# Two-layer transformer trunk with sparse attention, dense FFN and mixture of experts

A Trainium2 kernel in Tile, and a series of changes to it. Each change is traced through the code, then its result is given.

The kernel carries 256 tokens of width 1024, in two 128-row blocks of `h`, through a top-k attention, a dense FFN, an attention with compressed and uncompressed branches, and a mixture of eight experts. Weights stream from HBM into `raw` tiles, and `split` turns many of them into a high and a low part, so that `mm3` forms each of those products from three matmuls into PSUM. Vector and scalar instructions evacuate PSUM, apply rope, softmax and gating, and the PE transposes what the next matmul needs. Pools give each tag a fixed number of slots, and the dependencies between tiles order the engines. Generators such as `compressed`, `pick` and `back` interleave the preparation of later work, or the end of earlier work, with the current matmuls.

## The inputs

The reference program's inputs, by name, type and shape:

~~~text
x: float32 [1, 256, 1024]
c: float32 [1, 1024]
positions: int32 [1, 256]
attn_gain: float32 [2, 1024]
ffn_gain: float32 [2, 1024]
w_ada: float32 [2, 1024, 6144]
b_ada: float32 [2, 6144]
a_w_in: float32 [1, 1024, 2120]
a_w_out: float32 [1, 1024, 1024]
b_w_q: float32 [1, 1024, 1072]
b_w_out: float32 [1, 1024, 1024]
kv_gain: float32 [1024]
w_kv_ada: float32 [1024, 2048]
b_kv_ada: float32 [2048]
w_kv: float32 [1024, 1536]
cmp_pe_k: float32 [32, 64]
cmp_w1_k: float32 [2048, 256]
cmp_w2_k: float32 [256, 64]
cmp_pe_v: float32 [32, 64]
cmp_w1_v: float32 [2048, 256]
cmp_w2_v: float32 [256, 64]
ffn_w_gate: float32 [1, 1024, 2816]
ffn_w_up: float32 [1, 1024, 2816]
ffn_w_down: float32 [1, 2816, 1024]
moe_w_router: float32 [1, 1024, 8]
moe_w_gate: float32 [1, 8, 1024, 3584]
moe_w_up: float32 [1, 8, 1024, 3584]
moe_w_down: float32 [1, 8, 3584, 1024]
final_gain: float32 [1024]
~~~

## The kernel

This version passes the check below. Parts that the changes do not touch are left out, as marked.

~~~python
from contextlib import ExitStack
import numpy as np
import concourse.bass as bass
import concourse.tile as tile
from concourse import mybir
from concourse.masks import make_identity
from concourse._compat import with_exitstack
F32 = mybir.dt.float32
F32R = mybir.dt.float32r
BF16 = mybir.dt.bfloat16
I32 = mybir.dt.int32
U32 = mybir.dt.uint32
AF = mybir.ActivationFunctionType
ALU = mybir.AluOpType
AX = mybir.AxisListType
PSUM = bass.MemoryType.PSUM
D = 1024
SEQ = 256
NT = 2
NH = 16
NKV = 4
GRP = 4
HD = 64
IDXH = 8
TOPK = 64
NCMP = 15
DFF = 2816
NE = 8
DFFE = 3584
EPS = 1e-6
NEG = -1e30
SENT = -3e38
INV_FREQ = np.array([
# ... lines 34 to 39 left out
def trunk(ctx: ExitStack, tc: tile.TileContext, I, out, dbg=None):
    nc = tc.nc
    V, S, G, T = nc.vector, nc.scalar, nc.gpsimd, nc.tensor
    dbg = dbg or {}
    def dump(name, ap):
        if name in dbg:
            nc.sync.dma_start(dbg[name], ap)
    const = ctx.enter_context(tc.tile_pool(name="const", bufs=1))
    small = ctx.enter_context(tc.tile_pool(name="small", bufs=3))
    psum = ctx.enter_context(tc.tile_pool(name="ps", bufs=1, space=PSUM))
    hlp = ctx.enter_context(tc.tile_pool(name="hl", bufs=4))
    rawp = ctx.enter_context(tc.tile_pool(name="raw", bufs=8))
    xrp = ctx.enter_context(tc.tile_pool(name="xr", bufs=1))
    phA = ctx.enter_context(ExitStack())
    vec = phA.enter_context(tc.tile_pool(name="vec", bufs=1))
    up = phA.enter_context(tc.tile_pool(name="up", bufs=1))
    stAda = ExitStack()
    adap = stAda.enter_context(tc.tile_pool(name="ada", bufs=1))
    once, ring = [], [lambda: rawp.tile([128, 2048], F32, name="raw")]
    def raw_tile():
        if once:
            return once.pop(0)()
        ring.append(ring.pop(0))
        return ring[-1]()
    def ps_mm():
        return psum.tile([128, 512], F32, name="mm", bufs=4)
    def ps_tp():
        return psum.tile([128, 512], F32, name="tp", bufs=2)
    def ps_y():
        return psum.tile([128, 512], F32, name="y", bufs=2)
    ccol = const.tile([128, 8], F32, name="ccol")
    nc.sync.dma_start(ccol, I["c"].rearrange("o (p j) -> (o p) j", j=8))
    cact = const.tile([128, 8], F32, name="cact")
    S.activation(cact, ccol, AF.Silu)
    identF = const.tile([128, 128], F32, name="identF")
    make_identity(nc, identF)
    identB = const.tile([128, 128], BF16, name="identB")
    make_identity(nc, identB)
    onesF = const.tile([128, 128], F32, name="onesF")
    G.memset(onesF, 1.0)
    cz = const.tile([128, 8, 32], F32, name="cz")
    G.memset(cz, 0.0)
    V.tensor_copy(cz[:, :, 0], cact)
    halves = const.tile([128, 2], F32, name="halves")
# ... lines 84 to 86 left out
    h = const.tile([128, NT, D], F32, name="h")
    x_src = I["x"].rearrange("o (t p) d -> p (o t) d", p=128)
    vrow = adap.tile([40, 128], F32, name="vrow")
# ... lines 90 to 92 left out
    brow = adap.tile([112, 128], F32, name="brow")
    nc.scalar.dma_start(brow[0:96], I["b_ada"].rearrange("l (k p) -> (l k) p", p=128))
    nc.scalar.dma_start(brow[96:112], I["b_kv_ada"].rearrange("(k p) -> k p", p=128))
    prow = const.tile([2, 128], I32, name="prow")
    nc.scalar.dma_start(prow, I["positions"].rearrange("o (t p) -> (o t) p", p=128))
    invb = const.tile([128, 32], F32, name="invb")
    inv = I["inv_freq"]
    nc.scalar.dma_start(invb, bass.AP(tensor=inv.tensor, offset=inv.offset, ap=[[0, 128], [1, 32]]))
    cb = const.tile([128, 256], F32, name="cb")
# ... lines 102 to 104 left out
    cbB = const.tile([128, 256], BF16, name="cbB")
# ... lines 106 to 108 left out
    gcol = const.tile([128, 40], F32, name="gcol")
# ... lines 110 to 112 left out
    bcol = const.tile([128, 112], F32, name="bcol")
    V.tensor_copy(bcol, tp[:, 0:112])
    act, wait = [cact], []
    def zero_of(dep):
        zero = small.tile([128, 1], F32, name="hold", bufs=6)
        V.tensor_scalar(zero.bitcast(I32), dep.bitcast(I32), 0, None, op0=ALU.bitwise_and)
        return zero
    def hold(*zeros):
        wait.extend(zeros)
    def hold_ada(dep):
        act[0] = small.tile([128, 8], F32, name="act", bufs=2)
        V.tensor_scalar(act[0], cact, zero_of(dep), None, op0=ALU.add)
    def ada(pool, w, col):
        acc = pool.tile([128, 1024], F32, name="acc", bufs=2)
# ... lines 127 to 137 left out
    def cols(acc, n):
        p = ps_tp()
        for k in range(n // 128):
            T.matmul(p[:, k:k + 1], acc[:, k * 128:(k + 1) * 128], onesF[:, 0:1], start=True, stop=True)
        return p[:, 0:n // 128]
    def as_shift(dst, p, b0):
        V.tensor_tensor(dst, p, b0, op=ALU.add)
    def as_scale(dst, p, b0, g):
        V.scalar_tensor_tensor(dst, p, 1.0, b0, op0=ALU.add, op1=ALU.add)
        V.tensor_tensor(dst, dst, g, op=ALU.mult)
    def to_cols(dst, b0, gain=None):
        def end(acc):
            p = cols(acc, 1024)
            if gain is None:
                as_shift(dst, p, bcol[:, b0:b0 + 8])
            else:
                as_scale(dst, p, bcol[:, b0:b0 + 8], gcol[:, gain:gain + 8])
        return end
    def bias_rows(name, l, col, pool):
        dst = pool.tile([128, D], F32, name=name)
        b = I["b_ada"]
        nc.sync.dma_start(dst, bass.AP(tensor=b.tensor, offset=b.offset + l * 6 * D + col, ap=[[0, 128], [1, D]]))
        return dst
    def to_rows(dst):
        def end(acc):
            for n in range(2):
                c = slice(n * 512, (n + 1) * 512)
                p = ps_tp()
                T.matmul(p, onesF, acc[:, c], start=True, stop=True)
                V.tensor_tensor(dst[:, c], dst[:, c], p, op=ALU.add)
        return end
    ada_jobs = []
    def ada_job(pool, w, col, end):
        def steps():
            for acc in ada(pool, w, col):
                yield
            end(acc)
        ada_jobs.append(steps())
    def fill(n=1):
        while n > 0 and ada_jobs:
            try:
                next(ada_jobs[0])
                n -= 1
            except StopIteration:
                ada_jobs.pop(0)
    def ada_row(pool, w, col, end, bufs):
        wv = w.rearrange("(p j) n -> p j n", j=8)
        for n in range(2):
# ... lines 186 to 193 left out
            row = pool.tile([128, 512], F32, name="srow", bufs=bufs)
            S.copy(row, p)
            end(row, n)
    def row_to_cols(dst, b0, gain=None):
        def end(row, n):
            ns = slice(n * 4, n * 4 + 4)
            b = bcol[:, b0 + n * 4:b0 + n * 4 + 4]
            p = cols(row, 512)
            if gain is None:
                as_shift(dst[:, ns], p, b)
            else:
                as_scale(dst[:, ns], p, b, gcol[:, gain + n * 4:gain + n * 4 + 4])
        return end
    def row_to_rows(dst):
        def end(row, n):
            p = ps_tp()
            T.matmul(p, onesF, row, start=True, stop=True)
            c = slice(n * 512, (n + 1) * 512)
            V.tensor_tensor(dst[:, c], dst[:, c], p, op=ALU.add)
        return end
    def ada_pe(pool, w, col, end, bufs=2):
        ada_jobs.append(ada_row(pool, w, col, end, bufs))
    def drain(left=0):
        while len(ada_jobs) > left:
            fill()
    def column(name):
        return const.tile([128, 8], F32, name=name)
    stats = []
    def new_stats(after=None):
        zero = small.tile([128, 1], F32, name="zero", bufs=2)
        if after is None:
            G.memset(zero, 0.0)
        else:
            V.tensor_scalar(zero.bitcast(I32), after.bitcast(I32), 0, None, op0=ALU.bitwise_and)
        S.activation(zero, zero, AF.Sqrt)
        stats.append((small.tile([128, NT, 2], F32, name="ss", bufs=2), zero))
    def stat(t, n):
        ss, zero = stats[-1]
        junk = small.tile([128, 512], BF16, name="junk", bufs=1)
        S.activation(junk, h[:, t, n * 512:(n + 1) * 512], AF.Square, bias=zero, accum_out=ss[:, t, n:n + 1])
    def rstd(t, rs):
        ss = stats[-1][0]
        V.tensor_tensor(rs, ss[:, t, 0:1], ss[:, t, 1:2], op=ALU.add)
        V.tensor_scalar(rs, rs, 1.0 / D, EPS, op0=ALU.mult, op1=ALU.add)
        S.activation(rs, rs, AF.Sqrt)
        V.reciprocal(rs, rs)
    def rms(n=0, jobs=False):
        xr = xrp.tile([128, 2048], F32, name="xr").rearrange("p (t d) -> p t d", t=NT)
        res = []
        for t in range(NT):
            rs = small.tile([128, 1], F32, name="rs", bufs=4)
# ... lines 245 to 252 left out
    def split(hi, lo, src, zero=None, zhi=None):
        if zhi is None:
            S.copy(hi, src)
        else:
            S.activation(hi, src, AF.Identity, bias=zhi)
        if zero is None:
            V.tensor_tensor(lo, src, hi.bitcast(F32), op=ALU.subtract)
        else:
            V.scalar_tensor_tensor(lo, src, zero, hi.bitcast(F32), op0=ALU.add, op1=ALU.subtract)
    def new_u():
        return up.tile([128, 8, SEQ], F32R, name="uh"), up.tile([128, 8, SEQ], F32R, name="ul")
    def mod_T(xn, Ac, Bc, u=None, kks=range(4)):
        uh, ul = u or new_u()
        for kk in kks:
# ... lines 267 to 271 left out
            for i in range(2):
                k = kk * 2 + i
                pk = p[:, i * 256:(i + 1) * 256]
                u = small.tile([128, SEQ], F32, name="u", bufs=2)
# ... lines 276 to 288 left out
    HLW = 1024
    def split_parts(rv, kk, n):
        step = max(1, HLW // n)
        for k in range(0, kk, step):
            kn = min(step, kk - k)
            wh = hlp.tile([128, HLW], F32R, name="wh")
            wl = hlp.tile([128, HLW], F32R, name="wl")
            whv = wh[:, 0:kn * n].rearrange("p (k n) -> p k n", k=kn)
            wlv = wl[:, 0:kn * n].rearrange("p (k n) -> p k n", k=kn)
            split(whv, wlv, rv[:, k:k + kn], *(wait.pop(0) if wait else ()))
            for i in range(kn):
                yield k + i, whv[:, i], wlv[:, i]
    def parts(src, K, n, fills=0):
        for k0, kk, rv in stream(src, K, n, fills):
            for k, wh, wl in split_parts(rv, kk, n):
                yield k0 + k, wh, wl
    def mm3(dst, xh, xl, wh, wl, start, stop):
        T.matmul(dst, xh, wh, start=start, stop=False)
        T.matmul(dst, xl, wh, start=False, stop=False)
        T.matmul(dst, xh, wl, start=False, stop=stop)
# ... lines 309 to 320 left out
    def rope(ps, t, nh, dst, pool, dup=False, w=512):
        x = ps.rearrange("p (n d) -> p n d", d=HD)
        t1 = pool.tile([128, w], F32, name="t1", bufs=2)[:, 0:nh * HD].rearrange("p (n d) -> p n d", d=HD)
        t2 = pool.tile([128, w], F32, name="t2", bufs=1)[:, 0:nh * HD].rearrange("p (n d) -> p n d", d=HD)
# ... lines 325 to 338 left out
    def transposes(srcs):
        p = ps_tp()
        for i, s in enumerate(srcs):
            T.transpose(p[:, i * 128:(i + 1) * 128], s, identF)
        return p
    def residual(pt_of, gate, t, n):
        c = slice(n * 512, (n + 1) * 512)
        V.tensor_tensor(pt_of, pt_of, gate[:, c], op=ALU.mult)
        V.tensor_tensor(h[:, t, c], h[:, t, c], pt_of, op=ALU.add)
        stat(t, n)
    prowf = const.tile([2, 128], F32, name="prowf")
# ... lines 350 to 352 left out
    pos = const.tile([128, 2], F32, name="pos")
    V.tensor_copy(pos, tp[:, 0:2])
    CC = const.tile([128, NT, HD], F32, name="CC")
    SS = const.tile([128, NT, HD], F32, name="SS")
    MAGIC = 12582912.0
# ... lines 358 to 361 left out
    PI = 3.14159250259399
    ang = const.tile([128, NT, 32], F32, name="ang")
    red = const.tile([128, NT, 32], F32, name="red")
# ... lines 365 to 383 left out
    IDXC = ((1536, 320), (1856, 264))
# ... lines 385 to 387 left out
    for q in range(2):
        p = ps_y()
        for j0 in range(0, 8, 2):
# ... lines 391 to 394 left out
            for i in range(2):
                for j in range(2):
                    g = 64 * i + 32 * j
                    T.matmul(p[g:g + 32, :], cz[:, j0 + j], r[:, i, j], start=(j0 == 0), stop=(j0 == 6),
                             tile_position=(0, g))
            if q == 0 and j0 == 0:
                for t in range(NT):
                    nc.sync.dma_start(h[:, t], x_src[:, t])
# ... lines 403 to 407 left out
        srow = adap.tile([128, 512], F32, name="srow", bufs=2)
        S.copy(srow, p)
        p = ps_tp()[:, 0:8].rearrange("p (k i) -> p k i", i=2)
        for k in range(4):
            T.matmul(p[:, k], srow[:, k * 128:(k + 1) * 128], halves, start=True, stop=True)
        ks = slice(q * 4, q * 4 + 4)
        as_scale(Aa0[:, ks], p[:, :, 0], bcol[:, 8 + q * 4:12 + q * 4], gcol[:, ks])
        as_shift(Ba0[:, ks], p[:, :, 1], bcol[:, ks])
        uh, ul = mod_T(xn, Aa0, Ba0, u0, (q * 2, q * 2 + 1))
        for (c0, n), pt in zip(IDXC, pts):
            src = w_in[q * 512:(q + 1) * 512, c0:c0 + n]
            for k, wh, wl in parts(src, 4, n):
                for t in range(NT):
                    s = slice(t * 128, (t + 1) * 128)
                    k8 = q * 4 + k
                    mm3(pt[t][:, 0:n], uh[:, k8, s], ul[:, k8, s], wh, wl, k8 == 0, k8 == 7)
    dump("uh0", uh.bitcast(F32))
    dump("ul0", ul.bitcast(F32))
    stA = ExitStack()
    ap_ = stA.enter_context(tc.tile_pool(name="attA", bufs=1))
    iqT = ap_.tile([128, 4, SEQ], F32, name="iqT")
    ikT = ap_.tile([128, SEQ], F32, name="ikT")
    qT = ap_.tile([128, 8, SEQ], F32, name="qT")
    vA = ap_.tile([128, NT, 256], F32, name="vA")
    iw = ap_.tile([128, NT, IDXH], F32, name="iw")
    xi = [ap_.tile([128, 584], F32, name="xi", bufs=2) for t in range(NT)]
    for t in range(NT):
        S.copy(xi[t][:, 0:320], pts[0][t][:, 0:320])
        S.copy(xi[t][:, 320:584], pts[1][t][:, 0:264])
    for t in range(NT):
        s = slice(t * 128, (t + 1) * 128)
        riq = ap_.tile([128, 512], F32, name="rq", bufs=3)
        rik = ap_.tile([128, 128], F32, name="rik", bufs=2)
        rope(xi[t][:, 0:576], t, 9, (riq, rik), ap_, w=576)
        V.tensor_scalar(iw[:, t], xi[t][:, 576:584], float(IDXH ** -0.5 * HD ** -0.5), None, op0=ALU.mult)
        p = transposes([riq[:, i * 128:(i + 1) * 128] for i in range(4)])
        S.copy(iqT[:, :, s], p.rearrange("p (i t) -> p i t", i=4))
        p = transposes([rik])
        S.copy(ikT[:, s], p[:, 0:128])
    kT = ap_.tile([128, NKV, SEQ], F32, name="iqT")
    kv = proj(uh, ul, w_in[:, 1024:1536], 512)
    scs = []
    for t in range(NT):
        nk = (t + 1) * 128
        sc = ap_.tile([128, SEQ], F32, name="sc", bufs=2)[:, 0:nk]
        for iq in range(2):
            pp = [ps_mm() for _ in range(2)]
            for j in range(2):
                for i in range(2):
                    hs = slice(i * 64, (i + 1) * 64)
                    T.matmul(pp[i][:, j * 256:j * 256 + nk], iqT[hs, iq * 2 + j, t * 128:(t + 1) * 128], ikT[hs, 0:nk],
                             start=True, stop=True)
            for i in range(2):
                rl = ap_.tile([128, 2, SEQ], F32, name="pe", bufs=2)
                S.activation(rl[:, :, 0:nk], pp[i].rearrange("p (j k) -> p j k", j=2)[:, :, 0:nk], AF.Relu)
                for j in range(2):
                    ih = (iq * 2 + j) * 2 + i
                    V.scalar_tensor_tensor(sc, rl[:, j, 0:nk], iw[:, t, ih:ih + 1],
                                           cb[:, 256 - nk:256] if ih == 0 else sc, op0=ALU.mult, op1=ALU.add)
        scs.append(sc)
    dump("sc1", scs[1])
    for t in range(NT):
        rk = ap_.tile([128, 512], F32, name="rq", bufs=3)
# ... lines 471 to 474 left out
    selB = [ap_.tile([128, (t + 1) * 128], BF16, name=f"selB{t}") for t in range(NT)]
    for n in range(2):
        pt = proj(uh, ul, w_in[:, n * 512:(n + 1) * 512], 512)
        sc = scs[n]
        m8 = ap_.tile([128, 8], F32, name="m8", bufs=2)
# ... lines 480 to 484 left out
        for t in range(NT):
            rq = ap_.tile([128, 512], F32, name="rq", bufs=3)
            rope(pt[t], t, 8, rq, ap_, w=576)
            p = transposes([rq[:, i * 128:(i + 1) * 128] for i in range(4)])
            S.activation(qT[:, n * 4:(n + 1) * 4, t * 128:(t + 1) * 128], p.rearrange("p (i t) -> p i t", i=4),
                         AF.Copy, scale=0.125)
    def new_o(pool):
        return pool.tile([128, 8, SEQ], F32R, name="uh"), pool.tile([128, 8, SEQ], F32R, name="ul")
# ... lines 493 to 499 left out
    for t in range(NT):
        nk = (t + 1) * 128
        ts = slice(t * 128, (t + 1) * 128)
        for gg in range(2):
            po = ps_y()
            for g in (gg * 2, gg * 2 + 1):
                fill(1)
                pp = [ps_mm()[:, 0:2 * nk].rearrange("p (j k) -> p j k", j=2) for _ in range(2)]
                for j in range(2):
                    for i in range(2):
                        T.matmul(pp[i][:, j], identB, selB[t], start=True, stop=False)
                    for i in range(2):
                        hs = slice(i * 64, (i + 1) * 64)
                        T.matmul(pp[i][:, j], qT[hs, g * 2 + j, ts], kT[hs, g, 0:nk], start=False, stop=True)
                for i in range(2):
                    mx = small.tile([128, 2], F32, name="mx")
                    V.tensor_reduce(mx, pp[i], axis=AX.X, op=ALU.max, negate=True)
                    pe = ap_.tile([128, 2, SEQ], F32, name="pe", bufs=2)
                    sm = small.tile([128, 2], F32, name="sm")
                    for j in range(2):
                        S.activation(pe[:, j, 0:nk], pp[i][:, j], AF.Exp, bias=mx[:, j:j + 1], accum_out=sm[:, j:j + 1])
                    rs = small.tile([128, 2], F32, name="rs2")
                    V.reciprocal(rs, sm)
                    for j in range(2):
                        V.tensor_scalar(pe[:, j, 0:nk], pe[:, j, 0:nk], rs[:, j:j + 1], None, op0=ALU.mult)
                    p = transposes([pe[:, j, kb * 128:(kb + 1) * 128] for j in range(2) for kb in range(t + 1)])
                    pT = ap_.tile([128, 512], F32, name="pT", bufs=2)
                    S.copy(pT[:, 0:2 * nk], p[:, 0:2 * nk])
                    for j in range(2):
                        c = ((g % 2) * 2 + j) * 128
                        for kb in range(t + 1):
                            o = (j * (t + 1) + kb) * 128
                            T.matmul(po[i * 64:(i + 1) * 64, c:c + 128], vA[:, kb, g * 64:(g + 1) * 64],
                                     pT[:, o:o + 128], start=(kb == 0), stop=(kb == t))
            pov = po.rearrange("p (i q) -> p i q", i=4)
            gs = slice(gg * 4, gg * 4 + 4)
            S.copy(oh[:, gs, ts], pov)
            V.tensor_tensor(ol[:, gs, ts], pov, oh[:, gs, ts].bitcast(F32), op=ALU.subtract)
    stA.close()
    drain()
# ... lines 540 to 544 left out
    dump("h0", h)
    uh, ul = mod_T(rms(4, True), Af0, Bf0)
    dump("uf0", uh.bitcast(F32))
    def gated(pool, pg, pu, n, sgb=2):
        sg = pool.tile([128, 512], F32, name="sg", bufs=sgb)
        S.activation(sg[:, 0:n], pg[:, 0:n], AF.Silu)
        V.tensor_tensor(sg[:, 0:n], sg[:, 0:n], pu[:, 0:n], op=ALU.mult)
        return sg
    def hidden_T(th, tl, sg, n):
        p = transposes([sg[:, i * 128:(i + 1) * 128] for i in range(n // 128)])
        pv = p[:, 0:n].rearrange("p (i t) -> p i t", t=128)
        kb = n // 128
        S.copy(th[:, 0:kb], pv)
        V.tensor_tensor(tl[:, 0:kb], pv, th[:, 0:kb].bitcast(F32), op=ALU.subtract)
        return th, tl
    stF = ExitStack()
    fp = stF.enter_context(tc.tile_pool(name="ffn", bufs=1))
    main = ring[0]
    once[:] = [main] * 6 + [lambda n=n: fp.tile([128, 2048], F32, name=n) for n in ("ff", "ht0", "ht1")]
    ring[:] = [main] * 8 + [lambda: fp.tile([128, 2048], F32, name="fraw")]
# ... lines 565 to 572 left out
    def ffn_T(block):
        v = fp.tile([128, 2048], F32, name=f"ht{block[0] // 512 % 2}").bitcast(F32R).rearrange(
            "p (t u k c) -> p t u k c", t=NT, u=2, k=4)
        return [hidden_T(v[:, t, 0], v[:, t, 1], block[2][t], block[1]) for t in range(NT)]
    def ffn_down(blocks, ht, last=False):
# ... lines 578 to 583 left out
        if not ff:
            ff.append(fp.tile([128, 2048], F32, name="ff").rearrange("p (t d) -> p t d", t=NT))
# ... lines 586 to 625 left out
    bp = stB.enter_context(tc.tile_pool(name="attB", bufs=1))
    stC = ExitStack()
    cmp_ = stC.enter_context(tc.tile_pool(name="cmpB", bufs=1))
    xn = rms(4)
    kh, kl = mod_T(xn, Akv, Bkv)
    wr = const.tile([128, 8, NE], F32, name="wr")
    nc.sync.dma_start(wr, I["moe_w_router"][0].rearrange("(k p) e -> p k e", p=128))
    wrs = const.tile([128, 8, NE], F32, name="wrs")
# ... lines 634 to 637 left out
    wrb = const.tile([128, NE], F32, name="wrb")
# ... lines 639 to 643 left out
    kT = bp.tile([128, NKV, 2, SEQ], F32, name="kT")
    vB = bp.tile([128, NT, 2, 256], F32, name="vB")
    qT = bp.tile([128, 8, SEQ], F32, name="qT")
    w_kv = I["w_kv"]
    peT = {}
    for sfx in "kv":
        perow = cmp_.tile([16, 128], F32, name="perow", bufs=1)
# ... lines 651 to 653 left out
        peT[sfx] = cmp_.tile([128, 16], F32, name="peT", bufs=2)
        V.tensor_copy(peT[sfx], p[:, 0:16])
    w2k = cmp_.tile([128, 2, 2, HD], F32, name="w2k")
    w2v = cmp_.tile([128, 2, HD], F32, name="w2v")
# ... lines 658 to 660 left out
    KT2 = [cmp_.tile([128, NKV, SEQ], F32, name=f"KT2{i}") for i in range(2)]
    pt = proj(kh, kl, w_kv[:, 0:512], 512, fills=1)
    for t in range(NT):
        rk = bp.tile([128, 512], F32, name="rq", bufs=2)
        rope(pt[t][:, 0:256], t, 4, rk, bp, dup=True)
        rv = bp.tile([128, 512], F32, name="rq", bufs=2)
# ... lines 667 to 676 left out
    for br in range(2):
        pt = proj(kh, kl, w_kv[:, (br + 1) * 512:(br + 2) * 512], 512, fills=1)
        for t in range(NT):
            rk = bp.tile([128, 512], F32, name="rq", bufs=2)
# ... lines 681 to 685 left out
    for kt, sfx in zip(KT2, "kv"):
        X = cmp_.tile([128, 16, NKV, NCMP], F32, name="X", bufs=2)
# ... lines 688 to 701 left out
    hr = cmp_.tile([128, 256], F32, name="hr", bufs=1)
# ... lines 703 to 707 left out
    for i, hr in enumerate(hid):
# ... lines 709 to 712 left out
        hd = cmp_.tile([128, 2, NKV, 32], F32, name="hid", bufs=2)
# ... lines 714 to 721 left out
    kcT = bp.tile([128, NKV, NCMP], F32, name="kcT")
    V.tensor_copy(kcT, p[:, 0:128].rearrange("p (g n) -> p g n", g=4)[:, :, 0:15])
    dump("kcT", kcT)
    VCP = bp.tile([128, NKV, 2, 128], F32, name="VCP")
    G.memset(VCP, 0.0)
    p = ps_tp()
    for g in range(NKV):
        for cbk in range(2):
            hv = cmp_.tile([128, 4, 32], F32, name="hv", bufs=2)
# ... lines 731 to 733 left out
    for hi in range(4):
        rows = slice(hi * 32, hi * 32 + 32)
        V.tensor_copy(VCP[rows, :, hi // 2, (hi % 2) * 64:(hi % 2 + 1) * 64],
                      p[rows, 0:256].rearrange("p (g d) -> p g d", g=4))
    dump("vcp", VCP.rearrange("p g j m -> p (g j) m"))
    stC.close()
    cp = stB.enter_context(tc.tile_pool(name="cp", bufs=1))
    w_q = I["b_w_q"][0]
    sg = bp.tile([128, NT, NH, 3], F32, name="sgate")
    cbias = cp.tile([128, NT, NCMP], F32, name="cbias")
    valid = cp.tile([128, NT], F32, name="valid")
    G.memset(cbias, 0.0)
    G.memset(valid, 1.0)
    for t in range(NT):
        G.affine_select(cbias[:, t], cbias[:, t], pattern=[[-16, NCMP]], compare_op=ALU.is_ge, fill=NEG,
                        base=t * 128 - 31, channel_multiplier=1)
    G.affine_select(valid[:, 0:1], valid[:, 0:1], pattern=[[0, 1]], compare_op=ALU.is_ge, fill=0.0, base=-31,
                    channel_multiplier=1)
    pcT = cp.tile([128, NKV, SEQ], F32, name="pcT")
    def compressed(gg, t, ps):
        ts = slice(t * 128, (t + 1) * 128)
        rs_ = slice(gg * 4, gg * 4 + 4)
        pp = [ps()[:, 0:60].rearrange("p (r n) -> p r n", r=4) for _ in range(2)]
        for r in range(4):
            pr = gg * 4 + r
            for i in range(2):
                hs = slice(i * 64, (i + 1) * 64)
                T.matmul(pp[i][:, r], qT[hs, pr, ts], kcT[hs, pr // 2], start=True, stop=True)
        s = cp.tile([128, 2, 4, NCMP], F32, name="scmp", bufs=2)
        for i in range(2):
            V.tensor_tensor(s[:, i], pp[i], cbias[:, t, None, :].to_broadcast([128, 4, NCMP]), op=ALU.add)
        sv = s.rearrange("p i r n -> p (i r) n")
        mx = small.tile([128, 8], F32, name="mx16", bufs=2)
        V.tensor_reduce(mx, sv, axis=AX.X, op=ALU.max)
        V.tensor_tensor(sv, sv, mx[:, :, None].to_broadcast([128, 8, NCMP]), op=ALU.subtract)
        S.activation(sv, sv, AF.Exp)
        sm = small.tile([128, 8], F32, name="sm16", bufs=2)
        V.tensor_reduce(sm, sv, axis=AX.X, op=ALU.add)
        rs = small.tile([128, 8], F32, name="rs16", bufs=2)
        V.reciprocal(rs, sm)
        rsv = rs.rearrange("p (i r) -> p i r", i=2)
        V.scalar_tensor_tensor(rsv, rsv, valid[:, t:t + 1],
                               sg[:, t].rearrange("p (r i) b -> p i r b", i=2)[:, :, rs_, 0], op0=ALU.mult, op1=ALU.mult)
        pc = cp.tile([128, 8, 32], F32, name="pc", bufs=2)
        G.memset(pc, 0.0)
        V.tensor_tensor(pc.rearrange("p (r i) n -> p i r n", i=2)[:, :, :, 0:15], s,
                        rsv[:, :, :, None].to_broadcast([128, 2, 4, NCMP]), op=ALU.mult)
        yield
        p = transposes([pc[:, g * 4:(g + 1) * 4].rearrange("p i n -> p (i n)") for g in range(2)])
        S.copy(pcT[:, gg * 2:gg * 2 + 2, ts], p[:, 0:256].rearrange("p (g q) -> p g q", g=2))
    for c0, n, nh in ((768, 304, 4), (0, 512, 8), (512, 256, 4)):
        pt = proj(uh, ul, w_q[:, c0:c0 + n], n, fills=1)
        for t in range(NT):
            if n == 304:
                gx = small.tile([128, 48], F32, name="gx")
# ... lines 789 to 791 left out
            rq = bp.tile([128, 512], F32, name="rq", bufs=2)
            rope(pt[t][:, 0:nh * HD], t, nh, rq[:, 0:nh * HD], bp)
            p = transposes([rq[:, i * 128:(i + 1) * 128] for i in range(nh // 2)])
            S.activation(qT[:, c0 // 128:c0 // 128 + nh // 2, t * 128:(t + 1) * 128],
                         p[:, 0:nh * HD].rearrange("p (i t) -> p i t", t=128), AF.Copy, scale=0.125)
        if c0 == 0:
            first = compressed(0, 0, ps_y)
            next(first)
    next(first, None)
    ada_pe(bp, w_ada[1], 5120, row_to_rows(gf1), 1)
    drain()
    oh, ol = new_o(up)
    for gg in range(2):
        for t in range(NT):
            nk = (t + 1) * 128
            kbs = t + 1
            ts = slice(t * 128, (t + 1) * 128)
            po = ps_y()
            cnext = iter(()) if gg and t else compressed(gg or t, 1 - t, ps_mm)
            for g in (gg * 2, gg * 2 + 1):
                next(cnext, None)
                for j in range(2):
                    pr = g * 2 + j
                    c = ((g % 2) * 2 + j) * 128
                    pp = [ps_mm()[:, 0:2 * nk].rearrange("p (b k) -> p b k", b=2) for _ in range(2)]
                    for i in range(2):
                        hs = slice(i * 64, (i + 1) * 64)
                        T.matmul(pp[i], qT[hs, pr, ts], kT[hs, g, :, 0:nk], start=True, stop=False)
                    for i in range(2):
                        T.matmul(pp[i][:, :, nk - 128:nk], identB, cbB[:, None, 128:256].to_broadcast([128, 2, 128]),
                                 start=False, stop=True)
                    T.matmul(po[:, c:c + 128], VCP[:, g, j], pcT[:, g, ts], start=True, stop=False)
                    for i in range(2):
                        hd = pr * 2 + i
                        mx = small.tile([128, 2], F32, name="mx")
                        V.tensor_reduce(mx, pp[i], axis=AX.X, op=ALU.max, negate=True)
                        pe = cp.tile([128, 2, SEQ], F32, name="pe", bufs=3)
                        sm = small.tile([128, 2], F32, name="sm")
                        for b in range(2):
                            S.activation(pe[:, b, 0:nk], pp[i][:, b], AF.Exp, bias=mx[:, b:b + 1], accum_out=sm[:, b:b + 1])
                        rs = small.tile([128, 2], F32, name="rs2")
                        V.reciprocal(rs, sm)
                        V.tensor_tensor(rs, rs, sg[:, t, hd, 1:3], op=ALU.mult)
                        for b in range(2):
                            V.tensor_scalar(pe[:, b, 0:nk], pe[:, b, 0:nk], rs[:, b:b + 1], None, op0=ALU.mult)
                        p = transposes([pe[:, b, kb * 128:(kb + 1) * 128] for b in range(2) for kb in range(kbs)])
                        pT = cp.tile([128, 512], F32, name="pT", bufs=3)
                        S.copy(pT[:, 0:2 * nk], p[:, 0:2 * nk])
                        for b in range(2):
                            for kb in range(kbs):
                                o = (b * kbs + kb) * 128
                                T.matmul(po[i * 64:(i + 1) * 64, c:c + 128], vB[:, kb, b, g * 64:(g + 1) * 64],
                                         pT[:, o:o + 128], start=False, stop=(b == 1 and kb == t))
            pov = po.rearrange("p (i q) -> p i q", i=4)
            gs = slice(gg * 4, gg * 4 + 4)
            S.copy(oh[:, gs, ts], pov)
            V.tensor_tensor(ol[:, gs, ts], pov, oh[:, gs, ts].bitcast(F32), op=ALU.subtract)
    stB.close()
    raw2 = ctx.enter_context(tc.tile_pool(name="raw2", bufs=2, side="right"))
    mq = ctx.enter_context(tc.tile_pool(name="moeq", bufs=1, side="right"))
    latep = ctx.enter_context(tc.tile_pool(name="late", bufs=1, side="right"))
    st3 = ExitStack()
    raw3 = st3.enter_context(tc.tile_pool(name="raw3", bufs=1, side="right"))
    stP = ExitStack()
    pre = stP.enter_context(tc.tile_pool(name="pre", bufs=1, side="right"))
    xh = mq.tile([128, NT, D], F32R, name="xh")
    xl = mq.tile([128, NT, D], F32R, name="xl")
    io = mq.tile([128, 256], F32, name="iota")
    G.iota(io, pattern=[[1, 256]], base=1, channel_multiplier=0, allow_small_or_imprecise_dtypes=True)
    tri = mq.tile([128, 128], F32, name="tri")
    G.memset(tri, 1.0)
    G.affine_select(tri, tri, pattern=[[1, 128]], compare_op=ALU.is_ge, fill=0.0, base=0, channel_multiplier=-1)
    hT = pre.tile([128, 8, SEQ], F32, name="hT")
    rs = mq.tile([128, NT], F32, name="rsr")
    sel = mq.tile([128, NT, NE], F32, name="sel")
    gate = mq.tile([128, NT, NE], F32, name="egate")
    rk = mq.tile([128, NT, NE], F32, name="rk")
    lgp = [ps_y() for _ in range(NT)]
    pick2 = []
    def router(n):
        for t in range(NT):
            for k in range(n * 4, n * 4 + 4):
                T.matmul(lgp[t][:, 0:NE], hT[:, k, t * 128:(t + 1) * 128], wr[:, k], start=(k == 0), stop=(k == 7))
    def turned(t, n):
        ts = slice(t * 128, (t + 1) * 128)
        p = transposes([h[:, t, (n * 4 + i) * 128:(n * 4 + i + 1) * 128] for i in range(4)])
        (V.tensor_copy if t else S.copy)(hT[:, n * 4:n * 4 + 4, ts], p.rearrange("p (i q) -> p i q", i=4))
    def choose(t):
        lg = mq.tile([128, NE], F32, name="lg", bufs=2)
# ... lines 881 to 883 left out
        m8 = small.tile([128, 8], F32, name="m8")
        V.max(m8, lg)
        ix = small.tile([128, 8], U32, name="ix")
        V.max_index(ix, m8, lg)
        ixf = small.tile([128, 2], F32, name="ixf")
        V.tensor_scalar(ixf, ix[:, 0:2], 1.0, None, op0=ALU.add)
        m0 = small.tile([128, NE], F32, name="m0")
        m1_ = small.tile([128, NE], F32, name="m1")
# ... lines 892 to 913 left out
    def low():
        for t in range(NT):
            r = rs[:, t:t + 1]
            if t == 1:
                r = mq.tile([128, 1], F32, name="rs2")
                V.tensor_scalar(r, rs[:, t:t + 1], zero_of(rk[:, 1, 0:1]), None, op0=ALU.add)
            V.scalar_tensor_tensor(xl[:, t], h[:, t], r, xh[:, t].bitcast(F32), op0=ALU.mult, op1=ALU.subtract)
        hold((first, None), *[(zero_of(xl[:, 1, 0:1]), first)] * 3)
# ... lines 922 to 924 left out
    mp = ctx.enter_context(tc.tile_pool(name="moe", bufs=1))
    main, wide = ring[0], lambda: raw2.tile([128, 2048], F32, name="raw")
    once[:] = [main] * 2 + [lambda: raw3.tile([128, 2048], F32, name="raw")] + [main] * 6 + [wide] * 2 \
        + [lambda: xrp.tile([128, 2048], F32, name="xr"), lambda: latep.tile([128, 2048], F32, name="late")]
    ring[:] = [main] * 8 + [wide] * 2
    def gates(dep):
        zero = zero_of(dep)
        for t, (m8, m0, m1_) in enumerate(pick2):
            w = small.tile([128, 4], F32, name="w4")
# ... lines 934 to 940 left out
    SLOTS = [128] * 4 + [64] * 4
    ORDER = [0, 4, 1, 5, 2, 6, 3, 7]
    rkS = mq.tile([128, NT, NE], F32, name="rkS")
    gateS = mq.tile([128, NT, NE], F32, name="gateS")
    place, over = {0: 0}, []
    def rank():
# ... lines 947 to 949 left out
        cnt = mp.tile([128, NE], F32, name="cnt", bufs=1)
        V.tensor_copy(cnt, p[:, 0:NE])
        key = mp.tile([128, NE], F32, name="key", bufs=1)
        V.scalar_tensor_tensor(key, cnt, 8.0, io[:, 0:NE], op0=ALU.mult, op1=ALU.subtract)
        V.tensor_scalar(key[:, 0:1], key[:, 0:1], 1e5, None, op0=ALU.add)
        k8 = mp.tile([128, 8], F32, name="k8", bufs=1)
        V.max(k8, key)
        ix = mq.tile([128, 8], U32, name="place")
        V.max_index(ix, k8, key)
        ixf = mp.tile([128, NE], F32, name="ixp", bufs=1)
        V.tensor_scalar(ixf, ix, 1.0, None, op0=ALU.add)
        one = mp.tile([128, NE, NE], F32, name="one", bufs=1)
        V.tensor_tensor(one, io[:, None, 0:NE].to_broadcast([128, NE, NE]),
                        ixf[:, :, None].to_broadcast([128, NE, NE]), op=ALU.is_equal)
        cS = mp.tile([128, NE], F32, name="cS", bufs=1)
        for dst, src in ((cS, cnt), *[(d[:, t], x[:, t]) for d, x in ((rkS, rk), (gateS, gate)) for t in range(NT)]):
            w = mp.tile([128, NE, NE], F32, name="byplace", bufs=2)
            V.tensor_tensor(w, one, src[:, None, :].to_broadcast([128, NE, NE]), op=ALU.mult)
            V.tensor_reduce(dst, w, axis=AX.X, op=ALU.add)
        mx = mp.tile([128, 2], F32, name="cmax", bufs=1)
        V.tensor_reduce(mx, cS.rearrange("p (u r) -> p u r", u=2), axis=AX.X, op=ALU.max)
        V.tensor_scalar(mx[:, 1:2], mx[:, 1:2], 64.0, mx[:, 0:1], op0=ALU.add, op1=ALU.max)
        cint = mq.tile([128, 1], I32, name="cint")
        V.tensor_copy(cint, mx[:, 1:2])
        over.append(cint)
        return ix.bitcast(I32)
    def count():
        return nc.values_load(over[0][0:1, 0:1], min_val=0, max_val=512,
                              skip_runtime_bounds_check_because="counts of 256 tokens")
    def expert_of(r, ix):
        if r not in place:
            place[r] = nc.values_load(ix[0:1, r:r + 1], engines=(mybir.EngineType.SP,), min_val=0, max_val=NE - 1,
                                      skip_runtime_bounds_check_because="an index among 8")
    def weights(w, r):
        e = place[r]
        if isinstance(e, int):
            return I[w][0, e]
        return I[w][0][bass.ds(e, 1)].rearrange("o k n -> (o k) n")
    turn_of = [0, 0]
    def heavy_inputs():
        turn_of[0] += 1
        e = mp.tile([128, 2048], F32, name=f"e{turn_of[0] % 2}")
        return [e[:, j * 1024:(j + 1) * 1024].bitcast(F32R).rearrange("p (k c) -> p k c", k=8) for j in range(2)]
    light_room = []
    def light_part(i):
        if not light_room:
            light_room.append(xrp.tile([128, 2048], F32, name="xr"))
            gfx = light_part(2)
            V.tensor_copy(gfx[0:64], gf1[0:64, 0:512])
            V.tensor_copy(gfx[64:128], gf1[64:128, 512:1024])
        return light_room[0][:, i * 512:(i + 1) * 512]
    def light_inputs():
        turn_of[1] += 1
        return light_part(turn_of[1] % 2).rearrange("p (k c) -> p k c", k=8)
    CHS = [(c, min(1024, DFFE - c)) for c in range(0, DFFE, 1024)]
    hid_pool, late = [], []
    def pick(heavy, light, ranks, bases, got):
        P = mp.tile([128, NT, 256], F32R, name="P", bufs=2)
# ... lines 1008 to 1023 left out
        for kk in range(4):
# ... lines 1025 to 1034 left out
            for i in range(2):
                k = kk * 2 + i
                c, b = Af1[:, k:k + 1], Bf1[:, k:k + 1]
                if heavy is not None:
                    u = small.tile([128, SEQ], F32, name="u", bufs=2)[:, 0:128]
# ... lines 1040 to 1047 left out
    def hidden(r, c0, n, x, between):
        pgu = []
        for w in ("moe_w_gate", "moe_w_up"):
            src = weights(w, r)[:, c0:c0 + n]
            if SLOTS[r] == 128:
                pz = [ps_mm() for _ in range(n // 512)]
                for k, wh, wl in parts(src, 8, n):
                    for i, p in enumerate(pz):
                        cs = slice(i * 512, (i + 1) * 512)
                        mm3(p, x[0][:, k], x[1][:, k], wh[:, cs], wl[:, cs], k == 0, k == 7)
                    if k % 2 and between:
                        between.pop(0)()
            else:
                pz = [ps_mm()]
                for k0, kn, rv in stream(src, 8, n):
                    for k in range(k0, k0 + kn):
                        for i in range(2):
                            T.matmul(pz[0][64 * i:64 * i + 64, 0:n // 2], x[:, k], rv[:, k - k0, i * n // 2:(i + 1) * n // 2],
                                     start=(k == 0), stop=(k == 7))
                        if k % 2 and between:
                            between.pop(0)()
            pgu.append(pz)
        if not hid_pool:
            st3.close()
            hid_pool.append(ctx.enter_context(tc.tile_pool(name="hid", bufs=1, side="right")))
        return [gated(hid_pool[0], pg, pu, 512 if SLOTS[r] == 128 else n // 2) for pg, pu in zip(*pgu)]
    def slots(r, P):
        PT = hid_pool[0].tile([128, NT, 128], F32R, name="PT", bufs=2)
        p = ps_tp()
        for t in range(NT):
            T.transpose(p[:, t * 128:(t + 1) * 128], P[:, t].bitcast(F32), identF)
        S.copy(PT, p[:, 0:256].rearrange("p (t q) -> p t q", t=NT))
        p = ps_tp()
        for t in range(NT):
            T.matmul(p[:, 0:1], P[:, t].bitcast(F32), gateS[:, t, r:r + 1], start=(t == 0), stop=(t == 1))
        gs = small.tile([128, 1], F32, name="gs", bufs=4)
        V.tensor_copy(gs, p[:, 0:1])
        return PT, gs
    def late_room():
        if not late:
            late.append(latep.tile([128, 2048], F32, name="late"))
        return late[0]
    def turned_hidden(r, sg, n):
        if SLOTS[r] == 128:
            return hidden_T(*[hid_pool[0].tile([128, 4, 128], F32R, name=x, bufs=2) for x in ("th", "tl")], sg, 512)
        p = transposes([sg[:, i * 128:(i + 1) * 128] for i in range(n // 256)])
        lh = hid_pool[0].tile([128, 4, 128], F32, name="lh", tag="th", bufs=2)
        S.copy(lh[:, 0:n // 256], p[:, 0:n // 2].rearrange("p (i t) -> p i t", t=128))
        return lh
    def down(r, c0, n, tt, py):
        src = weights("moe_w_down", r)[c0:c0 + n]
        if SLOTS[r] == 128:
# ... lines 1100 to 1112 left out
    def back(r, py, PT, gs, last):
        light = SLOTS[r] == 64
        for nn in range(2):
# ... lines 1116 to 1122 left out
            for t in range(NT):
                p = ps_tp()
                T.matmul(p, PT[rows, t], yh[rows], start=True, stop=False)
                T.matmul(p, PT[rows, t], yl[rows], start=False, stop=True)
                V.tensor_tensor(h[:, t, c], h[:, t, c], p, op=ALU.add)
                if last:
                    stat(t, nn)
    def experts(bases, first):
        got, at, py, ht = {}, {}, {}, {}
        steps = pick(0, None, rk if first else rkS, bases, got)
        next(steps)
        if first:
# ... lines 1135 to 1141 left out
        between = []
        def finish(r, c0, n):
            if c0 == 0:
                py[r] = [ps_y() for _ in range(SLOTS[r] // 64)]
            down(r, c0, n, ht.pop((r, c0)), py[r])
        prev = None
        for at_, r in enumerate(ORDER):
# ... lines 1149 to 1152 left out
            for c0, n in CHS:
                sg = hidden(r, c0, n, x, between)
                while between:
                    between.pop(0)()
                for _ in range(2 if c0 else 0):
                    next(nxt, None)
                if c0 == 0:
                    at[r] = slots(r, P)
                    if first:
                        for q in ORDER[at_ + 1:at_ + 2]:
                            expert_of(q, ix)
                if prev is not None:
                    finish(*prev)
                    if prev[1] + prev[2] == DFFE:
                        steps = back(prev[0], py[prev[0]], *at[prev[0]], False)
                        next(steps)
                        between += [lambda: None, lambda: next(steps), lambda: next(steps, None)]
                prev = r, c0, n
                def turn(i, key=prev, sg=sg):
                    ht.setdefault(key[:2], []).append(turned_hidden(key[0], sg[i], key[2]))
                between[0:0] = [lambda i=i, turn=turn: turn(i) for i in range(len(sg))]
        new_stats(sg[-1][:, 0:1])
        while between:
            between.pop(0)()
        finish(*prev)
        for _ in back(prev[0], py[prev[0]], *at[prev[0]], True):
            pass
    experts([0] * NE, True)
    most = count()
    rs = small.tile([128, NT], F32, name="rsf", bufs=1)
# ... lines 1183 to 1199 left out
_INS = ['x', 'c', 'positions', 'attn_gain', 'ffn_gain', 'w_ada', 'b_ada', 'a_w_in', 'a_w_out', 'b_w_q', 'b_w_out',
# ... lines 1201 to 1203 left out
def kernel(**inputs):
# ... lines 1205 to 1208 left out
    for name in _INS + ["inv_freq"]:
        a = INV_FREQ if name == "inv_freq" else np.ascontiguousarray(inputs[name])
        arrays["in_" + name] = a
        aps[name] = nc.dram_tensor("in_" + name, a.shape, mybir.dt.from_np(a.dtype), kind="ExternalInput").ap()
    out = nc.dram_tensor("out_0", (1, SEQ, D), F32, kind="ExternalOutput").ap()
# ... lines 1214 to 1218 left out
~~~

## The check

Each version is built for the chip and then run in the instruction-level simulator with its race detector on. The run must end, and the outputs must be finite and agree with the reference within bounds. A version can fail by a data race (a PSUM bank conflict among them), a semaphore race, a deadlock, NaN or inf, wrong values, a read of memory that it has not written, or a refusal by the build. The simulator fills memory that was never written with NaN and refuses most reads of bytes that still belong to an earlier tile. Tile gives a tile its slot at its first write; tiles of one tag take their slots in the order in which the code first writes them, while other ready work may be reordered; a deadlock over slots is found when the kernel is built.

## Change 1, to the kernel above

~~~diff
--- before.py
+++ after.py
@@ -430,7 +430,7 @@
     qT = ap_.tile([128, 8, SEQ], F32, name="qT")
     vA = ap_.tile([128, NT, 256], F32, name="vA")
     iw = ap_.tile([128, NT, IDXH], F32, name="iw")
-    xi = [ap_.tile([128, 584], F32, name="xi", bufs=2) for t in range(NT)]
+    xi = [ap_.tile([128, 584], F32, name="xi", bufs=4) for t in range(NT)]
     for t in range(NT):
         S.copy(xi[t][:, 0:320], pts[0][t][:, 0:320])
         S.copy(xi[t][:, 320:584], pts[1][t][:, 0:264])
@@ -511,6 +511,7 @@
                     for i in range(2):
                         hs = slice(i * 64, (i + 1) * 64)
                         T.matmul(pp[i][:, j], qT[hs, g * 2 + j, ts], kT[hs, g, 0:nk], start=False, stop=True)
+                pT = []
                 for i in range(2):
                     mx = small.tile([128, 2], F32, name="mx")
                     V.tensor_reduce(mx, pp[i], axis=AX.X, op=ALU.max, negate=True)
@@ -522,15 +523,14 @@
                     V.reciprocal(rs, sm)
                     for j in range(2):
                         V.tensor_scalar(pe[:, j, 0:nk], pe[:, j, 0:nk], rs[:, j:j + 1], None, op0=ALU.mult)
-                    p = transposes([pe[:, j, kb * 128:(kb + 1) * 128] for j in range(2) for kb in range(t + 1)])
-                    pT = ap_.tile([128, 512], F32, name="pT", bufs=2)
-                    S.copy(pT[:, 0:2 * nk], p[:, 0:2 * nk])
-                    for j in range(2):
-                        c = ((g % 2) * 2 + j) * 128
-                        for kb in range(t + 1):
-                            o = (j * (t + 1) + kb) * 128
-                            T.matmul(po[i * 64:(i + 1) * 64, c:c + 128], vA[:, kb, g * 64:(g + 1) * 64],
-                                     pT[:, o:o + 128], start=(kb == 0), stop=(kb == t))
+                    p = transposes([pe[:, j, kb * 128:(kb + 1) * 128] for kb in range(t + 1) for j in range(2)])
+                    pT.append(ap_.tile([128, 584], F32, name="xi", bufs=4))
+                    S.copy(pT[i][:, 0:2 * nk], p[:, 0:2 * nk])
+                c = (g % 2) * 256
+                for kb in range(t + 1):
+                    for i in range(2):
+                        T.matmul(po[i * 64:(i + 1) * 64, c:c + 256], vA[:, kb, g * 64:(g + 1) * 64],
+                                 pT[i][:, kb * 256:(kb + 1) * 256], start=(kb == 0), stop=(kb == t))
             pov = po.rearrange("p (i q) -> p i q", i=4)
             gs = slice(gg * 4, gg * 4 + 4)
             S.copy(oh[:, gs, ts], pov)
@@ -774,7 +774,7 @@
         rsv = rs.rearrange("p (i r) -> p i r", i=2)
         V.scalar_tensor_tensor(rsv, rsv, valid[:, t:t + 1],
                                sg[:, t].rearrange("p (r i) b -> p i r b", i=2)[:, :, rs_, 0], op0=ALU.mult, op1=ALU.mult)
-        pc = cp.tile([128, 8, 32], F32, name="pc", bufs=2)
+        pc = bp.tile([128, 512], F32, name="t2", bufs=1)[:, 0:256].rearrange("p (h n) -> p h n", h=8)
         G.memset(pc, 0.0)
         V.tensor_tensor(pc.rearrange("p (r i) n -> p i r n", i=2)[:, :, :, 0:15], s,
                         rsv[:, :, :, None].to_broadcast([128, 2, 4, NCMP]), op=ALU.mult)
@@ -810,6 +810,7 @@
             cnext = iter(()) if gg and t else compressed(gg or t, 1 - t, ps_mm)
             for g in (gg * 2, gg * 2 + 1):
                 next(cnext, None)
+                pT = [cp.tile([128, 4, 2, 128], F32, name="pT", bufs=4) for _ in range(2)]
                 for j in range(2):
                     pr = g * 2 + j
                     c = ((g % 2) * 2 + j) * 128
@@ -825,7 +826,7 @@
                         hd = pr * 2 + i
                         mx = small.tile([128, 2], F32, name="mx")
                         V.tensor_reduce(mx, pp[i], axis=AX.X, op=ALU.max, negate=True)
-                        pe = cp.tile([128, 2, SEQ], F32, name="pe", bufs=3)
+                        pe = bp.tile([128, 512], F32, name=("rq", "t1")[i], bufs=2).rearrange("p (b k) -> p b k", b=2)
                         sm = small.tile([128, 2], F32, name="sm")
                         for b in range(2):
                             S.activation(pe[:, b, 0:nk], pp[i][:, b], AF.Exp, bias=mx[:, b:b + 1], accum_out=sm[:, b:b + 1])
@@ -835,13 +836,17 @@
                         for b in range(2):
                             V.tensor_scalar(pe[:, b, 0:nk], pe[:, b, 0:nk], rs[:, b:b + 1], None, op0=ALU.mult)
                         p = transposes([pe[:, b, kb * 128:(kb + 1) * 128] for b in range(2) for kb in range(kbs)])
-                        pT = cp.tile([128, 512], F32, name="pT", bufs=3)
-                        S.copy(pT[:, 0:2 * nk], p[:, 0:2 * nk])
-                        for b in range(2):
-                            for kb in range(kbs):
-                                o = (b * kbs + kb) * 128
-                                T.matmul(po[i * 64:(i + 1) * 64, c:c + 128], vB[:, kb, b, g * 64:(g + 1) * 64],
-                                         pT[:, o:o + 128], start=False, stop=(b == 1 and kb == t))
+                        S.copy(pT[i][:, 0:2 * kbs, j], p[:, 0:2 * nk].rearrange("p (o q) -> p o q", q=128))
+                c = (g % 2) * 256
+                for b in range(2):
+                    for kb in range(kbs):
+                        for i in range(2):
+                            T.matmul(po[i * 64:(i + 1) * 64, c:c + 256], vB[:, kb, b, g * 64:(g + 1) * 64],
+                                     pT[i][:, b * kbs + kb], start=(b + kb == 0), stop=(b == 1 and kb == t))
+                        if b + kb == 0:
+                            for j in range(2):
+                                T.matmul(po[:, c + j * 128:c + j * 128 + 128], VCP[:, g, j], pcT[:, g, ts],
+                                         start=False, stop=False)
             pov = po.rearrange("p (i q) -> p i q", i=4)
             gs = slice(gg * 4, gg * 4 + 4)
             S.copy(oh[:, gs, ts], pov)
~~~

The change widens both attentions' value matmuls to two heads at a time, keeps `pT` for both `i` (in tag `xi`, and four `cp` slots), and moves `pc` and `pe` onto `bp` tags. Two things are to be checked: whether `po` receives the `VCP` product exactly once per column, and whether `pc` can release the single `t2` slot before `rope` needs it again.

The kept line `T.matmul(po[:, c:c + 128], VCP[:, g, j], pcT[:, g, ts], start=True, stop=False)` runs in the `j` loop. After that loop the `vB` matmuls with `b + kb == 0` have `start=True` over the same 256 columns, `i = 0` on partitions 0-63 and `i = 1` on 64-127. On the Trainium skill's PSUM page such a matmul clears the written bits of its bank and quadrants and overwrites its columns, so the early product is lost. The new `VCP` matmul has `start=False` and adds once. For the odd `g`, the columns of the even `g` are finished and keep their data.

`next(first)` runs in the round `c0 == 0`, the second of three. It writes `pc` into the only `t2` slot of `bp` and stops at `yield`. The transposes that read `pc` come with `next(first, None)`, after the loop.

Between them the round `c0 = 512` calls `rope` twice, and its `t2` waits for `pc`. The transposes of `pc` need a `tp` tile. That round's two `tp` tiles, for `rq`, must be first written before it. `rq` is filled by the waiting `rope`, so the circle closes on one slot.

Verdict: it deadlocks.

Result: the version deadlocked.

~~~text
DeadlockException: Deadlock detected!
Tile t2_4142 (needed by I-4144, InstTensorTensor from kernel.py::326) is waiting for a slot of tag 't2' (without tag= or offset=, a tile's tag is its name) of pool 'attB' (bufs=1); all of that tag's slots are held by t2_4077.
Tile wh_5144 (needed by I-5146, InstTensorCopy from kernel.py::255) is waiting for a slot of tag 'wh' (without tag= or offset=, a tile's tag is its name) of pool 'hl' (bufs=4); all of that tag's slots are held by wh_5046, wh_5062, wh_5080, wh_5096.
Tile srow_4197 (needed by I-4198, InstTensorCopy from kernel.py::195) is waiting for a slot of tag 'srow' (without tag= or offset=, a tile's tag is its name) of pool 'attB' (bufs=1); all of that tag's slots are held by srow_4179.
[cut]
~~~

## Change 2, to the kernel above

~~~diff
--- before.py
+++ after.py
@@ -430,7 +430,7 @@
     qT = ap_.tile([128, 8, SEQ], F32, name="qT")
     vA = ap_.tile([128, NT, 256], F32, name="vA")
     iw = ap_.tile([128, NT, IDXH], F32, name="iw")
-    xi = [ap_.tile([128, 584], F32, name="xi", bufs=2) for t in range(NT)]
+    xi = [ap_.tile([128, 584], F32, name="xi", bufs=4) for t in range(NT)]
     for t in range(NT):
         S.copy(xi[t][:, 0:320], pts[0][t][:, 0:320])
         S.copy(xi[t][:, 320:584], pts[1][t][:, 0:264])
@@ -511,6 +511,7 @@
                     for i in range(2):
                         hs = slice(i * 64, (i + 1) * 64)
                         T.matmul(pp[i][:, j], qT[hs, g * 2 + j, ts], kT[hs, g, 0:nk], start=False, stop=True)
+                pT = []
                 for i in range(2):
                     mx = small.tile([128, 2], F32, name="mx")
                     V.tensor_reduce(mx, pp[i], axis=AX.X, op=ALU.max, negate=True)
@@ -522,15 +523,14 @@
                     V.reciprocal(rs, sm)
                     for j in range(2):
                         V.tensor_scalar(pe[:, j, 0:nk], pe[:, j, 0:nk], rs[:, j:j + 1], None, op0=ALU.mult)
-                    p = transposes([pe[:, j, kb * 128:(kb + 1) * 128] for j in range(2) for kb in range(t + 1)])
-                    pT = ap_.tile([128, 512], F32, name="pT", bufs=2)
-                    S.copy(pT[:, 0:2 * nk], p[:, 0:2 * nk])
-                    for j in range(2):
-                        c = ((g % 2) * 2 + j) * 128
-                        for kb in range(t + 1):
-                            o = (j * (t + 1) + kb) * 128
-                            T.matmul(po[i * 64:(i + 1) * 64, c:c + 128], vA[:, kb, g * 64:(g + 1) * 64],
-                                     pT[:, o:o + 128], start=(kb == 0), stop=(kb == t))
+                    p = transposes([pe[:, j, kb * 128:(kb + 1) * 128] for kb in range(t + 1) for j in range(2)])
+                    pT.append(ap_.tile([128, 584], F32, name="xi", bufs=4))
+                    S.copy(pT[i][:, 0:2 * nk], p[:, 0:2 * nk])
+                c = (g % 2) * 256
+                for kb in range(t + 1):
+                    for i in range(2):
+                        T.matmul(po[i * 64:(i + 1) * 64, c:c + 256], vA[:, kb, g * 64:(g + 1) * 64],
+                                 pT[i][:, kb * 256:(kb + 1) * 256], start=(kb == 0), stop=(kb == t))
             pov = po.rearrange("p (i q) -> p i q", i=4)
             gs = slice(gg * 4, gg * 4 + 4)
             S.copy(oh[:, gs, ts], pov)
@@ -759,7 +759,7 @@
             for i in range(2):
                 hs = slice(i * 64, (i + 1) * 64)
                 T.matmul(pp[i][:, r], qT[hs, pr, ts], kcT[hs, pr // 2], start=True, stop=True)
-        s = cp.tile([128, 2, 4, NCMP], F32, name="scmp", bufs=2)
+        s = cp.tile([128, 2, 4, NCMP], F32, name="scmp", bufs=1)
         for i in range(2):
             V.tensor_tensor(s[:, i], pp[i], cbias[:, t, None, :].to_broadcast([128, 4, NCMP]), op=ALU.add)
         sv = s.rearrange("p i r n -> p (i r) n")
@@ -774,7 +774,7 @@
         rsv = rs.rearrange("p (i r) -> p i r", i=2)
         V.scalar_tensor_tensor(rsv, rsv, valid[:, t:t + 1],
                                sg[:, t].rearrange("p (r i) b -> p i r b", i=2)[:, :, rs_, 0], op0=ALU.mult, op1=ALU.mult)
-        pc = cp.tile([128, 8, 32], F32, name="pc", bufs=2)
+        pc = bp.tile([128, 512], F32, name="t2", bufs=1)[:, 0:256].rearrange("p (h n) -> p h n", h=8)
         G.memset(pc, 0.0)
         V.tensor_tensor(pc.rearrange("p (r i) n -> p i r n", i=2)[:, :, :, 0:15], s,
                         rsv[:, :, :, None].to_broadcast([128, 2, 4, NCMP]), op=ALU.mult)
@@ -810,9 +810,9 @@
             cnext = iter(()) if gg and t else compressed(gg or t, 1 - t, ps_mm)
             for g in (gg * 2, gg * 2 + 1):
                 next(cnext, None)
+                pT = [cp.tile([128, 4, 2, 128], F32, name="pT", bufs=4) for _ in range(2)]
                 for j in range(2):
                     pr = g * 2 + j
-                    c = ((g % 2) * 2 + j) * 128
                     pp = [ps_mm()[:, 0:2 * nk].rearrange("p (b k) -> p b k", b=2) for _ in range(2)]
                     for i in range(2):
                         hs = slice(i * 64, (i + 1) * 64)
@@ -820,12 +820,11 @@
                     for i in range(2):
                         T.matmul(pp[i][:, :, nk - 128:nk], identB, cbB[:, None, 128:256].to_broadcast([128, 2, 128]),
                                  start=False, stop=True)
-                    T.matmul(po[:, c:c + 128], VCP[:, g, j], pcT[:, g, ts], start=True, stop=False)
                     for i in range(2):
                         hd = pr * 2 + i
                         mx = small.tile([128, 2], F32, name="mx")
                         V.tensor_reduce(mx, pp[i], axis=AX.X, op=ALU.max, negate=True)
-                        pe = cp.tile([128, 2, SEQ], F32, name="pe", bufs=3)
+                        pe = bp.tile([128, 512], F32, name=("rq", "t1")[i], bufs=2).rearrange("p (b k) -> p b k", b=2)
                         sm = small.tile([128, 2], F32, name="sm")
                         for b in range(2):
                             S.activation(pe[:, b, 0:nk], pp[i][:, b], AF.Exp, bias=mx[:, b:b + 1], accum_out=sm[:, b:b + 1])
@@ -835,13 +834,17 @@
                         for b in range(2):
                             V.tensor_scalar(pe[:, b, 0:nk], pe[:, b, 0:nk], rs[:, b:b + 1], None, op0=ALU.mult)
                         p = transposes([pe[:, b, kb * 128:(kb + 1) * 128] for b in range(2) for kb in range(kbs)])
-                        pT = cp.tile([128, 512], F32, name="pT", bufs=3)
-                        S.copy(pT[:, 0:2 * nk], p[:, 0:2 * nk])
-                        for b in range(2):
-                            for kb in range(kbs):
-                                o = (b * kbs + kb) * 128
-                                T.matmul(po[i * 64:(i + 1) * 64, c:c + 128], vB[:, kb, b, g * 64:(g + 1) * 64],
-                                         pT[:, o:o + 128], start=False, stop=(b == 1 and kb == t))
+                        S.copy(pT[i][:, 0:2 * kbs, j], p[:, 0:2 * nk].rearrange("p (o q) -> p o q", q=128))
+                c = (g % 2) * 256
+                for b in range(2):
+                    for kb in range(kbs):
+                        for i in range(2):
+                            T.matmul(po[i * 64:(i + 1) * 64, c:c + 256], vB[:, kb, b, g * 64:(g + 1) * 64],
+                                     pT[i][:, b * kbs + kb], start=(b + kb == 0), stop=(b == 1 and kb == t))
+                        if b + kb == 0:
+                            for j in range(2):
+                                T.matmul(po[:, c + j * 128:c + j * 128 + 128], VCP[:, g, j], pcT[:, g, ts],
+                                         start=False, stop=False)
             pov = po.rearrange("p (i q) -> p i q", i=4)
             gs = slice(gg * 4, gg * 4 + 4)
             S.copy(oh[:, gs, ts], pov)
~~~

The change widens both attentions' value matmuls to two heads, moves the `VCP` matmul after the first `vB` pair, puts `pT`, `pc` and `pe` on other tags or slots, and gives `scmp` one slot. Two things are to be checked: whether `pc` can release the single `t2` slot before `rope` needs it again, and whether each `start=True` into `po` leaves every needed partial sum intact.

`bp` has one `t2` slot, and `rope` takes a `t2` from it on every call in the query loop. In the round `c0 == 0`, after both `rope` calls, `next(first)` runs `compressed` up to its `yield`: `pc` is written in that slot. Its only later readers are the transposes after the `yield`, reached by `next(first, None)` behind the loop.

The round `c0 = 512` lies between. Its first `rope` needs `t2` and waits for `pc` to be read. Those transposes write a `tp` tile, and tiles of that tag are first written in code order, so they stand behind the two `tp` tiles that receive this round's `rq`. The first `rq` is filled by the `rope` that is waiting. One slot, and its holder waits on its waiter.

Into `po`, `start=True` occurs at `kb == 0` in the first attention and `b + kb == 0` in the second, for `i = 0` on two quadrants and `i = 1` on the other two. `VCP` follows both with `start=False` and adds. A start for the odd `g` clears bits of finished columns, not data. The sums are intact, but the build stops over `t2`.

Verdict: it deadlocks.

Result: the version deadlocked.

~~~text
DeadlockException: Deadlock detected!
Tile t2_4142 (needed by I-4144, InstTensorTensor from kernel.py::326) is waiting for a slot of tag 't2' (without tag= or offset=, a tile's tag is its name) of pool 'attB' (bufs=1); all of that tag's slots are held by t2_4077.
Tile wh_5128 (needed by I-5130, InstTensorCopy from kernel.py::255) is waiting for a slot of tag 'wh' (without tag= or offset=, a tile's tag is its name) of pool 'hl' (bufs=4); all of that tag's slots are held by wh_5030, wh_5046, wh_5064, wh_5080.
Tile srow_4197 (needed by I-4198, InstTensorCopy from kernel.py::195) is waiting for a slot of tag 'srow' (without tag= or offset=, a tile's tag is its name) of pool 'attB' (bufs=1); all of that tag's slots are held by srow_4179.
[cut]
~~~

## Change 3, to the kernel above

~~~diff
--- before.py
+++ after.py
@@ -511,6 +511,7 @@
                     for i in range(2):
                         hs = slice(i * 64, (i + 1) * 64)
                         T.matmul(pp[i][:, j], qT[hs, g * 2 + j, ts], kT[hs, g, 0:nk], start=False, stop=True)
+                pT = []
                 for i in range(2):
                     mx = small.tile([128, 2], F32, name="mx")
                     V.tensor_reduce(mx, pp[i], axis=AX.X, op=ALU.max, negate=True)
@@ -825,7 +826,7 @@
                         hd = pr * 2 + i
                         mx = small.tile([128, 2], F32, name="mx")
                         V.tensor_reduce(mx, pp[i], axis=AX.X, op=ALU.max, negate=True)
-                        pe = cp.tile([128, 2, SEQ], F32, name="pe", bufs=3)
+                        pe = bp.tile([128, 512], F32, name=("rq", "t1")[i], bufs=2).rearrange("p (b k) -> p b k", b=2)
                         sm = small.tile([128, 2], F32, name="sm")
                         for b in range(2):
                             S.activation(pe[:, b, 0:nk], pp[i][:, b], AF.Exp, bias=mx[:, b:b + 1], accum_out=sm[:, b:b + 1])
~~~

The change adds an empty list `pT` in the first attention and takes the second attention's `pe` from the `bp` tags `rq` and `t1`, two slots each, in place of three `cp` slots. Two things are to be checked: whether every earlier `rq` and `t1` tile can be released before `pe` needs its slot, and whether `transposes` reads only columns of `pe` already written.

In `bp`, the query loop takes `rq` as `[128, 512]` with `bufs=2`, and `rope` takes `t1` with width 512 and `bufs=2`. The new `pe` has that shape and count, so it adds no bytes, while `cp` gives up three tiles of 2048 bytes per partition. The last `rq` tiles before the attention are read by the transposes of their own `t`, and `t1` is local to `rope`. Inside the attention each `pe` is read by the transposes of the same `i`. `compressed`, the one generator that pauses here, takes `scmp` and `pc` from `cp`, so no `rq` or `t1` tile stays open over a `yield`. Each wait for an `rq` or `t1` slot therefore points only to instructions earlier in the code, and no circle forms.

The view has two halves of 256 columns. `S.activation` writes `pe[:, b, 0:nk]` for both `b`, with `nk = (t + 1) * 128`. `transposes` reads blocks `kb` in `range(kbs)`, with `kbs = t + 1`: for `t = 0` columns 0-127 of each half, for `t = 1` all 256. Only written columns are read.

The list `pT = []` is rebound by `pT = ap_.tile(...)` before any use.

Verdict: it passes the check.

Result: the version passed the check.
